# A change to a kernel

A Trainium2 kernel in raw Bass. Each change is traced through the code before it is run; then its result is given, and at the end why.

## The inputs

From the reference program:

~~~python
D_MODEL = 1024
BATCH = 1
SEQ = 512
DEPTH = 2
DEC_BATCH = 8
DEC_SEQ = 4
PAST_LEN = 1024
PAGE_SIZE = 128
DN_HEADS = 4
DN_DK = 128
DN_DV = 128
DN_CONV = 4
DN_CHUNK = 64
SW_QHEADS = 8
SW_KVHEADS = 2
SW_HD = 64
SW_GROUP = SW_QHEADS // SW_KVHEADS
WINDOW = 128
DN_QK_W = DN_HEADS * DN_DK
DN_V_W = DN_HEADS * DN_DV
CONV_DIM = 2 * DN_QK_W + DN_V_W
SW_Q_W = SW_QHEADS * SW_HD
SW_KV_W = SW_KVHEADS * SW_HD
MIX_W = DN_V_W + SW_Q_W
OFF_Z = CONV_DIM
OFF_B = OFF_Z + DN_V_W
OFF_A = OFF_B + DN_HEADS
OFF_SQ = OFF_A + DN_HEADS
OFF_SK = OFF_SQ + SW_Q_W
OFF_SV = OFF_SK + SW_KV_W
IN_DIM = OFF_SV + SW_KV_W
PK_HEADS = 8
N_KEYS = 128
N_EXPERTS = N_KEYS * N_KEYS
PK_QDIM = 256
PK_HALF = PK_QDIM // 2
PK_TOPK = 16
PEER_BLOCK = 128
EPS = 1e-6
kernel_name = 'hymba_deltanet_swa_sink_peer_adaln_step'
_drawn_inputs = setup_inputs
def setup_inputs(seed: int = 0) -> dict:
    key = jax.random.key(seed)
    ks = jax.random.split(key, 26)
    f32 = jnp.float32
    def nrm(k, shape, scale):
        return jax.random.normal(k, shape, f32) * scale
    n_buf = min(WINDOW, PAST_LEN)
    dt = jnp.exp(jax.random.uniform(ks[20], (DEPTH, DN_HEADS), f32, math.log(1e-3), math.log(1e-1)))
    return {
        'x_prompt': nrm(ks[0], (BATCH, SEQ, D_MODEL), 1.0),
        'x_sample': nrm(ks[1], (DEC_BATCH, DEC_SEQ, D_MODEL), 1.0),
        'state_delta': nrm(ks[2], (DEPTH, DEC_BATCH, DN_HEADS, DN_DK, DN_DV), 0.05),
        'state_conv': nrm(ks[3], (DEPTH, DEC_BATCH, DN_CONV - 1, CONV_DIM), 1.0),
        'cache_swa_k': nrm(ks[4], (DEPTH, DEC_BATCH, n_buf, SW_KVHEADS, SW_HD), 1.0),
        'cache_swa_v': nrm(ks[5], (DEPTH, DEC_BATCH, n_buf, SW_KVHEADS, SW_HD), 1.0),
        'c_prompt': nrm(ks[6], (BATCH, D_MODEL), 1.0),
        'c_sample': nrm(ks[7], (DEC_BATCH, D_MODEL), 1.0),
        'norm1_g': 1.0 + nrm(ks[8], (DEPTH, D_MODEL), 0.02),
        'norm2_g': 1.0 + nrm(ks[9], (DEPTH, D_MODEL), 0.02),
        'final_norm_g': 1.0 + nrm(ks[10], (D_MODEL,), 0.02),
        'w_ada': nrm(ks[11], (DEPTH, D_MODEL, 6 * D_MODEL), 0.5 * D_MODEL ** -0.5),
        'b_ada': nrm(ks[12], (DEPTH, 6 * D_MODEL), 0.01),
        'w_in': nrm(ks[13], (DEPTH, D_MODEL, IN_DIM), D_MODEL ** -0.5),
        'conv_w': nrm(ks[14], (DEPTH, DN_CONV, CONV_DIM), DN_CONV ** -0.5),
        'dn_a_log': jnp.log(jax.random.uniform(ks[15], (DEPTH, DN_HEADS), f32, 1.0, 16.0)),
        'dn_dt_bias': dt + jnp.log(-jnp.expm1(-dt)),
        'dn_norm_g': 1.0 + nrm(ks[16], (DEPTH, DN_DV), 0.02),
        'sw_sinks': nrm(ks[17], (DEPTH, SW_QHEADS), 0.5),
        'w_out': nrm(ks[18], (DEPTH, MIX_W, D_MODEL), MIX_W ** -0.5),
        'peer_wq': nrm(ks[19], (DEPTH, D_MODEL, PK_HEADS * PK_QDIM), D_MODEL ** -0.5),
        'peer_keys': nrm(ks[21], (DEPTH, PK_HEADS, 2, N_KEYS, PK_HALF), PK_HALF ** -0.5),
        'peer_u': nrm(ks[22], (DEPTH, N_EXPERTS, D_MODEL), D_MODEL ** -0.5),
        'peer_v': nrm(ks[23], (DEPTH, N_EXPERTS, D_MODEL), 0.5),
    }
def setup_inputs(seed=0):
    import zlib
    import numpy as np
    out = dict(_drawn_inputs(seed))
    spreads = {}
    factors = {'norm2_g': 3.242,
     'final_norm_g': 2.912,
     'b_ada': 2.787,
     'dn_norm_g': 6.074,
     'sw_sinks': 8.0}
    for name, (base, spread) in spreads.items():
        noise = np.random.default_rng([zlib.crc32(name.encode()), seed]).standard_normal(out[name].shape)
        drawn = base * np.exp(spread * noise) if base else spread * noise
        out[name] = __import__('jax').numpy.asarray(drawn.astype(out[name].dtype))
    for name, factor in factors.items():
        out[name] = (out[name] * factor).astype(out[name].dtype)
    return out
~~~

## The kernel

This version passes the check below. Parts that the changes do not touch are left out, as marked.

~~~python
from contextlib import ExitStack
import concourse.bass as bass
from concourse import mybir
F32 = mybir.dt.float32
U32 = mybir.dt.uint32
ALU = mybir.AluOpType
ACT = mybir.ActivationFunctionType
AX = mybir.AxisListType.X
P = 128
L = 2
D = 1024
KC = D // P
TILES = 4
UNITS = TILES + 1
NB, SLOTS = 8, 16
HIST = 3
H = 4
CH = 12
QH, HD = 8, 64
NKEY = 128
PKH = 8
TOPK = 16
NEXP = NKEY * NKEY
EXPERTS = PKH * TOPK
EPS = 1e-6
MISC = 264
LEVELS = 7
G = 2
R = 4
LAG = 2
PG = EXPERTS // G
SG = PG // 4
LG = TILES * PG + SG
CHUNKS = ["mod_a", "conv0", "conv1", "conv2", "swq", "z", "misc", "state", "cache",
          "wo0", "wo1", "mod_b", "wq0", "wq1", "wq2", "wq3", "keys"]
BIG = {"conv0": 0, "conv1": 1, "conv2": 2, "swq": 3, "z": 4, "wo0": 5, "wo1": 6,
       "wq0": 7, "wq1": 8, "wq2": 9, "wq3": 10}
PER_UNIT = dict(
# ... lines 39 to 46 left out
AHEAD = dict(x_mid=16, x_stored=16, idx_taken=1, x_out=1, keys_ps=1, wq_ps=1)
SEAMS = dict(norm1=1, conv0=1, conv1=1, conv2=1, swq=1, z=2, misc=2, qkv=2, qk=2, decay=2, kk=2,
             **{f"{at}{i}": 1 for i in range(LEVELS) for at in ("half", "level")},
             rhs=2, state=2, scores=3, softmax=3, pv=2, wo=2, norm2=2, wq0=1, wq1=1, wq2=1, wq3=1,
             keys=2, top0=2, top1=2, top2=1, top3=2, top4=2, top5=2)
assert sum(SEAMS.values()) == PG
DVE_STEPS = {"prompt": 61, "batch": 63}
ACT_STEPS = {"prompt": 1, "batch": 2}
def trunk(nc, ins, outs):
    with ExitStack() as ctx:
        def sb(name, shape, dt=F32):
            return ctx.enter_context(nc.sbuf_tensor(name, shape, dt))
        def ps(name, shape):
            return ctx.enter_context(nc.psum_tensor(name, shape, F32))
        def sem(name):
            return ctx.enter_context(nc.semaphore(name))
        W = sb("W", [P, 2, 4096])
        ubuf = sb("ubuf", [P, R, G, D])
        vbuf = sb("vbuf", [P, R, G, D])
        x = sb("x", [P, D])
        h = sb("h", [P, D])
        hz = sb("hz", [P, 2 * NB * 144])
        h2 = hz[:, 0:D]
        Z = hz[:, :].rearrange("p (i z) -> p i z", i=2)
# ... lines 71 to 74 left out
        qkv = sb("qkv", [P, CH, P])
        decay = sb("decay", [P, H, P])
        X, XT, AT = (uT[:, 4 * i:4 * i + 4, HIST:HIST + P] for i in range(3))
        BT = sb("BT", [P, H, P])
        U1 = sb("U1", [P, H, P])
        QK = sb("QK", [P, H, P])
        S = sb("S", [P, H, P])
# ... lines 82 to 86 left out
        J = sb("J", [P, 2, 2048])
# ... lines 88 to 114 left out
        level = [masks[:, (4 + i) * P:(5 + i) * P] for i in range(LEVELS)]
# ... lines 116 to 120 left out
        def sm(n):
            at_[0] += n
            return small[:, at_[0] - n:at_[0]]
# ... lines 124 to 126 left out
        gcol, egc, be, dl, r4 = sm(4), sm(4), sm(4), sm(4), sm(4)
        cdec, mx, es, rl = sm(32), sm(8), sm(8), sm(8)
        B = [ps(f"B{i}", [P, 512]) for i in range(6)]
        ACC = [ps(f"ACC{i}", [P, 512]) for i in range(2)]
# ... lines 131 to 141 left out
        bounce_out, bounce_in, cache_out = sem("bounce_out"), sem("bounce_in"), sem("cache_out")
        x0_in = sem("x0_in")
        dve_order, act_order, pool_order, settled = sem("dve_order"), sem("act_order"), sem("pool_order"), sem("settled")
        u_in = [sem(f"u_in{i}") for i in range(R)]
        v_in = [sem(f"v_in{i}") for i in range(R)]
        dots, gelu_sb, ag_sb, diag_sb, v_acc = sem("dots"), sem("gelu_sb"), sem("ag_sb"), sem("diag_sb"), sem("v_acc")
        c_in, wa_in, ba_in = sem("c_in"), [sem("wa_in0"), sem("wa_in1")], sem("ba_in")
        c_silu, mod_ps, mod_sum, mod_sb, mod_out = sem("c_silu"), sem("mod_ps"), sem("mod_sum"), sem("mod_sb"), sem("mod_out")
        V, A, T = nc.vector, nc.scalar, nc.tensor
        def spread(ap, n):
            return ap.unsqueeze(2).to_broadcast([P, ap.shape[1], n])
        def again(ap, n):
            return ap.unsqueeze(1).to_broadcast([P, n, ap.shape[1]])
        def wslot(chunk):
            return W[:, CHUNKS.index(chunk) % 2, :]
        def blocks(chunk):
            return wslot(chunk).rearrange("p (j k n) -> p j k n", j=4, k=KC)
        def cols(chunk):
            return wslot(chunk).rearrange("p (k n) -> p k n", k=KC)
        misc_w = wslot("misc")[:, 0:KC * MISC].rearrange("p (k n) -> p k n", k=KC)
        keys_w = wslot("keys")[:, 0:2048].rearrange("p (j n) -> p j n", j=16)
        SS = wslot("state").rearrange("p (b h d) -> p b h d", b=NB, h=H)
# ... lines 164 to 171 left out
        PT = J[:, 1, :].rearrange("p (j n) -> p j n", j=16)
        qpT = PT
        ET = U1
        RHS = BT
        fin = W[:, :, :].rearrange("p i (r d) -> p (i r) d", d=D)
        h3 = lambda ap: ap.rearrange("p (h n) -> p h n", h=H)
        arena = ubuf[:, :, :, :].rearrange("p a g d -> p (a g d)")
        mod9 = arena[0:9, 0:6 * D]
        bada9 = vbuf[0:9, :, :, :].rearrange("p a g d -> p (a g d)")[:, 0:6 * D]
        ng9 = hz[0:9, 0:D]
        ng9b = hz[0:9, D:2 * D]
        cT = small[:, 128:128 + 72]
        block = ctx.enter_context(nc.Block())
        def steps(eng, dense, peer, before=None, after=None):
            def both(kind, layer, tile, peer_kind=None):
                groups = peer(peer_kind, layer, tile - 1, layer * UNITS + tile - 1) if peer_kind else iter(())
                seams = []
                for seam in dense(kind, layer, tile, layer * UNITS + tile):
                    seams.append(seam)
                    for _ in range(SEAMS[seam]):
                        next(groups, None)
                assert seams == list(SEAMS), seams
                for _ in groups:
                    pass
            with eng.Fori(0, L) as layer:
                if before:
                    before(layer)
                both("prompt", layer, 0)
                with eng.Fori(1, TILES) as tile:
                    both("prompt", layer, tile, "prompt")
                if after:
                    after(layer)
                both("batch", layer, TILES, "prompt")
                for _ in peer("batch", layer, TILES, layer * UNITS + TILES):
                    pass
        def waiter(eng, u):
            def wait(name, n):
                eng.wait_ge(s[name], u * PER_UNIT[name] + AHEAD.get(name, 0) + n)
            return wait
        @block.sync
        def _(sp):
            def settle():
                sp.sem_inc(settled, 1)
            sp.dma_start(outs["xbuf"][0], ins["xs"]).then_inc(x0_in, 16)
            sp.dma_start(cT, ins["cT"]).then_inc(c_in, 16)
            sp.dma_start(ident[:], ins["ident"]).then_inc(const_in, 16)
            sp.dma_start(iota[:], ins["iota"]).then_inc(const_in, 16)
            sp.dma_start(sel[:], ins["sel"]).then_inc(sel_in, 16)
            for l in range(L):
                if l:
                    sp.wait_ge(mod_out, 16 * l)
                    settle()
                sp.dma_start(bada9, ins["b_ada"][l].partition_broadcast(9)).then_inc(ba_in, 16)
                sp.dma_start(ng9, ins["g1n"][l].partition_broadcast(9)).then_inc(ba_in, 16)
                sp.dma_start(ng9b, ins["g2n"][l].partition_broadcast(9)).then_inc(ba_in, 16)
                for j in range(12):
                    n = 12 * l + j
                    if n >= 2:
                        sp.wait_ge(mod_ps, n - 1)
                    sp.dma_start(W[:, n % 2, :], ins["w_ada"][l, j]).then_inc(wa_in[n % 2], 16)
                sp.wait_ge(mod_sb, l + 1)
                sp.dma_start(outs["mod"][l], mod9).then_inc(mod_out, 16)
            sp.wait_ge(mod_out, 16 * L)
            sp.wait_ge(x0_in, 16)
            def layer_start(layer):
                sp.wait_ge(s["x_stored"], 16 + 16 * UNITS * layer)
                settle()
                sp.dma_start(lcon[:], ins["lcon"][layer]).then_inc(layer_in, 16)
                sp.dma_start(cw[:], ins["cw"][layer]).then_inc(layer_in, 16)
            def prompt_end(layer):
                last = waiter(sp, layer * UNITS + TILES - 1)
                last("x_mid", 16)
                settle()
                last("tail_kept", 1)
                settle()
                last("kv_kept", 1)
                settle()
                sp.dma_start(outs["delta_p"][layer], S[:]).then_inc(p_stored, 16)
                sp.dma_start(outs["conv_p"][layer], uT[:, :, 0:HIST]).then_inc(p_stored, 16)
                sp.dma_start(outs["kv_p"][layer], kvtok[:, 0, :]).then_inc(p_stored, 16)
                sp.dma_start(hist, ins["hist"][layer]).then_inc(hist_in, 16)
            def dense(kind, layer, tile, u):
                wait = waiter(sp, u)
                batch = kind == "batch"
                wait("x_mid", 0)
                settle()
                sp.dma_start(x[:], outs["xbuf"][layer, tile]).then_inc(s["x_in"], 16)
                sp.dma_start(masks[:], ins["masks"][tile]).then_inc(s["masks_in"], 16)
                freed = dict(mod_a=("h_normed", 1), conv0=("conv_ps", 1), conv1=("conv_ps", 2),
                             conv2=("conv_ps", 3), swq=("swq_ps", 1), z=("z_ps", 1),
                             misc=("misc_ps", 1), wo0=("wo_ps", 1), wo1=("wo_ps", 2),
                             mod_b=("h2_sb", 1), wq0=("wq_ps", 1), wq1=("wq_ps", 2),
                             wq2=("wq_ps", 3), cache=("pv_ps", 1), before0=("keys_ps", 0), before1=("wq_ps", 0))
                last = ["before0", "before1"]
                seams = iter(SEAMS)
                for c in CHUNKS:
                    i = CHUNKS.index(c) % 2
                    if c == "conv1":
                        yield next(seams)
                    if c in ("state", "cache") and not batch:
                        continue
                    if last[i] == "state":
                        sp.wait_ge(s_stored, 16 * (layer + 1))
                    else:
                        wait(*freed[last[i]])
                    settle()
                    if last[i] == "mod_b":
                        sp.dma_start(outs["xbuf"][layer + 1, tile], x[:]).then_inc(s["x_mid"], 16)
                    last[i] = c
                    if c in BIG:
# ... lines 282 to 290 left out
                    else:
# ... lines 292 to 294 left out
                        src = mod_rows(layer, batch, rows[0] * D, n)
                    sp.dma_start(dst, src).then_inc(w_in[c], 16)
                    if c == "state":
                        sp.wait_ge(tails_sb, layer + 1)
                        settle()
                        sp.dma_start(outs["conv_s"][layer], tails).then_inc(tails_stored, 16)
                    if c == "cache":
                        sp.wait_ge(sup_sb, 4 * (layer + 1))
                        settle()
                        sp.dma_start(outs["delta_s"][layer], SS).then_inc(s_stored, 16)
                if batch:
                    for n, cache in enumerate(("k", "v")):
                        sp.dma_start(outs[cache + "_s"][layer, :, 0:P - 4, :],
                                     ins["cache_" + cache][layer, :, 4:P, :]).then_inc(cache_out, 16)
                        for b in range(NB):
                            lo = SLOTS * b + HIST
                            sp.dma_start(outs[cache + "_s"][layer, b, P - 4:P, :],
                                         kvtok[lo:lo + 4, 1, n * P:(n + 1) * P]).then_inc(cache_out, 16)
                    wait("topk_sb", 1)
                    settle()
                    sp.dma_start(outs["b_idx"], idx[:]).then_inc(bounce_out, 16)
                    sp.dma_start(outs["b_gate"], gate[:]).then_inc(bounce_out, 16)
                    sp.dma_start(outs["b_h2"], h2).then_inc(bounce_out, 16)
                    sp.wait_ge(bounce_out, 48 * (layer + 1))
                    settle()
                    EQ = EXPERTS // 4
                    for q in range(4):
                        for b in range(NB):
                            lo = 32 * q + 4 * b
                            r = slice(SLOTS * b + HIST, SLOTS * b + HIST + 4)
                            sp.dma_start(idx[lo:lo + 4, 0:EQ], outs["b_idx"][r, EQ * q:EQ * q + EQ]).then_inc(bounce_in, 16)
                            sp.dma_start(gate[lo:lo + 4, 0:EQ], outs["b_gate"][r, EQ * q:EQ * q + EQ]).then_inc(bounce_in, 16)
                            sp.dma_start(h2[lo:lo + 4, :], outs["b_h2"][r, :]).then_inc(bounce_in, 16)
                yield from seams
            def peer(kind, layer, tile, u):
                wait = waiter(sp, u)
                wait("x_stored", 0)
                settle()
                wait("x_mid", 16)
                settle()
                sp.dma_start(xp[:], outs["xbuf"][layer + 1, tile]).then_inc(s["xp_in"], 16)
                sp.dma_start(g2p[:], mod_rows(layer, kind == "batch", 5 * D, D)).then_inc(s["xp_in"], 16)
                yield
            def mod_rows(layer, batch, lo, n):
                m = outs["mod"][layer, :, lo:lo + n]
                if batch:
                    return m[1:9].unsqueeze(1).to_broadcast([NB, SLOTS, n])
                return m[0].partition_broadcast(P)
            steps(sp, dense, peer, layer_start, prompt_end)
            sp.wait_ge(s["x_stored"], 16 + 16 * L * UNITS)
            for tile in range(UNITS):
                sp.dma_start(fin[:, tile, :], outs["xbuf"][L, tile]).then_inc(fin_in, 16)
            sp.dma_start(fin[:, UNITS, :], ins["gfin"].partition_broadcast(P)).then_inc(fin_in, 16)
            for tile in range(UNITS):
                sp.wait_ge(fin_out, tile + 1)
                sp.dma_start(outs["y"][tile], fin[:, tile, :]).then_inc(fin_stored, 16)
            sp.wait_ge(fin_stored, 16 * UNITS)
            sp.wait_ge(s["x_stored"], 16 + 16 * L * UNITS)
            sp.wait_ge(p_stored, 48 + 48 * L)
            sp.wait_ge(s_stored, 16 * L)
# ... lines 355 to 358 left out
        def _(pool):
            g = nc.gpsimd
            g.memset(zeros[:], 0.0)
            g.memset(ones[:], 1.0).then_inc(cst, 1)
            pool.wait_ge(cst, 1)
            def settle():
                pool.sem_inc(settled, 1)
            def layer_start(layer):
                pool.wait_ge(p_stored, 48 + 48 * layer)
                pool.wait_ge(s["x_stored"], 16 + 16 * UNITS * layer)
                settle()
                g.tensor_copy(uT[:, :, 0:HIST], zeros[:, 0:CH * HIST].rearrange("p (c t) -> p c t", c=CH))
                g.tensor_copy(kcat[:, 0, :], zeros[:])
                g.tensor_copy(kvtok[:, 0, 0:P], zeros[:])
                g.tensor_copy(kvtok[:, 0, P:2 * P], zeros[:])
                for hh in range(H):
                    last = g.tensor_copy(S[:, hh, :], zeros[:])
                last.then_inc(reset, 1)
            def dense(kind, layer, tile, u):
                yield from SEAMS
            def peer(kind, layer, tile, u):
                wait = waiter(pool, u)
                batch = kind == "batch"
                if batch:
                    pool.wait_ge(bounce_in, 16 * 96 * (layer + 1))
                else:
                    wait("topk_sb", 1)
                settle()
                g.tensor_copy(idxp[:], idx[:]).then_inc(s["idx_taken"], 1)
                wait("idx_taken", 1)
                settle()
                groups = SG if batch else PG
                first = layer * LG + tile * PG
                with pool.Fori(0, groups // R) as i:
                    for par in range(R):
                        n = first + i * R + par
                        pool.wait_ge(dots, n + 1)
                        settle()
                        now = idxp[:, bass.ds(i * (R * G) + par * G, G)]
                        g.tensor_copy(idxu[:, par, :], now).then_inc(pool_order, 1)
                        pool.wait_ge(pool_order, n * 2 + 1)
                        settle()
                        for j in range(G):
                            off = bass.IndirectOffsetOnAxis(ap=idxu[:, par, j:j + 1], axis=0)
                            g.indirect_dma_start(out=ubuf[:, par, j, :], out_offset=None, in_=ins["peer_u"],
                                                 in_offset=off).then_inc(u_in[par], 16)
                        pool.wait_ge(v_acc, n + 1)
                        settle()
                        g.tensor_copy(idxv[:, par, :], now).then_inc(pool_order, 1)
                        pool.wait_ge(pool_order, n * 2 + 2)
                        settle()
                        for j in range(G):
                            off = bass.IndirectOffsetOnAxis(ap=idxv[:, par, j:j + 1], axis=0)
                            g.indirect_dma_start(out=vbuf[:, par, j, :], out_offset=None, in_=ins["peer_v"],
                                                 in_offset=off).then_inc(v_in[par], 16)
                yield
            steps(pool, dense, peer, layer_start)
        @block.scalar
        def _(act):
            state = {"base": 0, "n": 0}
            def link(instruction):
                state["n"] += 1
                instruction.then_inc(act_order, 1)
                act.wait_ge(act_order, state["base"] + state["n"])
            act.wait_ge(c_in, 16)
            A.activation(cT, cT, ACT.Silu).then_inc(c_silu, 1)
            def four(bank):
                return bank[:].rearrange("p (j n) -> p j n", j=4)
            def dense(kind, layer, tile, u):
                wait = waiter(act, u)
                batch = kind == "batch"
                a, b = ACT_STEPS["prompt"], ACT_STEPS["batch"]
# ... lines 431 to 433 left out
                def root(nth, ap):
                    wait("square_sb", nth)
                    A.activation(ap, ap, ACT.Sqrt).then_inc(s["root_sb"], 1)
                def expand(src):
                    n = nx[0]
                    if n >= 2:
                        act.wait_ge(z_used, 20 * layer + n - 1)
                    A.copy(Zd[n % 2], src.rearrange("p (b t) -> p b t", b=NB)).then_inc(z_made, 1)
                    nx[0] += 1
                def channels(i):
                    wait("conv_ps", i + 1)
                    return A.copy(uT[:, 4 * i:4 * i + 4, HIST:HIST + P], four(B[2 + i]))
# ... lines 446 to 564 left out
                assert state["n"] == ACT_STEPS[kind], ("ACT", kind, state["n"])
            def peer(kind, layer, tile, u):
                batch = kind == "batch"
                first = layer * LG + tile * PG
                pick = sel if batch else ident
                def diagonals(k):
                    act.wait_ge(ag_sb, first + k + 1)
                    act.wait_ge(v_acc, first + k + 1)
                    for j in range(G):
                        last = A.activation(diag[:, k % R, j, :], pick[:], ACT.Copy, scale=a4[:, k % R, 2, j:j + 1])
                    last.then_inc(diag_sb, 1)
                groups = SG if batch else PG
                for k in range(groups):
                    if k:
                        diagonals(k - 1)
                    act.wait_ge(dots, first + k + 1 + R)
                    A.activation(a4[:, k % R, 1, :], a4[:, k % R, 0, :], ACT.Gelu).then_inc(gelu_sb, 1)
                    yield
                diagonals(groups - 1)
                waiter(act, u)("x_out", 1)
                act.sem_inc(settled, 1)
                act.dma_start(outs["xbuf"][layer + 1, tile], xp[:]).then_inc(s["x_stored"], 16)
            act.wait_ge(const_in, 32)
            act.wait_ge(sel_in, 16)
            steps(act, dense, peer)
            for tile in range(UNITS):
                act.wait_ge(fin_sq, tile + 1)
                A.activation(ss, ss, ACT.Sqrt).then_inc(fin_root, 1)
        @block.vector
        def _(dve):
            state = {"base": 0, "n": 0}
            def link(instruction):
                state["n"] += 1
                instruction.then_inc(dve_order, 1)
                dve.wait_ge(dve_order, state["base"] + state["n"])
            def settle():
                dve.sem_inc(settled, 1)
            dve.sem_inc(dots, R)
            dve.sem_inc(v_acc, R)
            for name, n in AHEAD.items():
                dve.sem_inc(s[name], n)
            dve.sem_inc(p_stored, 48)
            dve.sem_inc(tails_stored, 16)
            dve.sem_inc(cache_out, 16 * 18)
            for l in range(L):
                dve.wait_ge(ba_in, 48 * (l + 1))
                for j in range(12):
                    dve.wait_ge(mod_ps, 12 * l + j + 1)
                    last = V.tensor_tensor(mod9[:, 512 * j:512 * j + 512], B[j % 2][0:9, :],
                                           bada9[:, 512 * j:512 * j + 512], ALU.add)
                    if j < 11:
                        last.then_inc(mod_sum, 1)
                last.then_inc(mod_sum, 1)
                dve.wait_ge(mod_sum, 12 * (l + 1))
                m = mod9
                V.scalar_tensor_tensor(m[:, D:2 * D], m[:, D:2 * D], 1.0, ng9, ALU.add, ALU.mult)
                V.scalar_tensor_tensor(m[:, 4 * D:5 * D], m[:, 4 * D:5 * D], 1.0, ng9b, ALU.add, ALU.mult).then_inc(mod_sb, 1)
            def norm(wait, nth, src, out, gain, shift):
                link(V.tensor_tensor_reduce(out, src, src, 1.0, 0.0, ALU.mult, ALU.add, ss))
                V.tensor_scalar(ss, ss, 1.0 / D, EPS, ALU.mult, ALU.add).then_inc(s["square_sb"], 1)
                wait("root_sb", nth)
                link(V.reciprocal(rs, ss))
                last = V.scalar_tensor_tensor(out, src, rs, gain, ALU.mult, ALU.mult)
                if shift is not None:
                    link(last)
                    last = V.tensor_tensor(out, out, shift, ALU.add)
                return last
            def dense(kind, layer, tile, u):
                wait = waiter(dve, u)
                batch = kind == "batch"
                a, b = DVE_STEPS["prompt"], DVE_STEPS["batch"]
# ... lines 636 to 642 left out
                if batch:
                    V.memset(hz[:], 0.0).then_inc(z_clear, 1)
                yield "conv1"
                yield "conv2"
# ... lines 647 to 848 left out
                V.tensor_tensor(g3, g3, spread(rn, TOPK), ALU.mult).then_inc(s["topk_sb"], 1)
                assert state["n"] == DVE_STEPS[kind], ("DVE", kind, state["n"])
                yield "top5"
            def peer(kind, layer, tile, u):
                wait = waiter(dve, u)
                batch = kind == "batch"
                first = layer * LG + tile * PG
                rounds = layer * (LG // R) + tile * (PG // R)
                if batch:
                    dve.wait_ge(bounce_in, 16 * 96 * (layer + 1))
                wait("topk_sb", 1)
                wait("x_out", 0)
                V.tensor_copy(h2p[:], h2)
                V.tensor_copy(gatep[:], gate[:]).then_inc(peer_order, 1)
                dve.wait_ge(peer_order, 2 * u + 1)
                def gated(k):
                    dve.wait_ge(gelu_sb, first + k + 1)
                    V.tensor_tensor(a4[:, k % R, 2, :], a4[:, k % R, 1, :], gatep[:, G * k:G * k + G],
                                    ALU.mult).then_inc(ag_sb, 1)
                groups = SG if batch else PG
                for k in range(groups):
                    if k:
                        gated(k - 1)
                    dve.wait_ge(u_in[k % R], (rounds + k // R + 1) * (16 * G))
                    for j in range(G):
                        last = V.tensor_tensor_reduce(ubuf[:, k % R, j, :], ubuf[:, k % R, j, :], h2p[:], 1.0, 0.0,
                                                      ALU.mult, ALU.add, a4[:, k % R, 0, j:j + 1])
                    last.then_inc(dots, 1)
                    yield
                gated(groups - 1)
                wait("acc_ps", 1)
                wait("xp_in", 32)
                for i in range(2):
                    last = V.tensor_tensor(h2p[:, 512 * i:512 * i + 512], ACC[i][:], g2p[:, 512 * i:512 * i + 512], ALU.mult)
                last.then_inc(peer_order, 1)
                dve.wait_ge(peer_order, 2 * u + 2)
                V.tensor_tensor(xp[:], xp[:], h2p[:], ALU.add).then_inc(s["x_out"], 1)
            dve.wait_ge(const_in, 32)
            steps(dve, dense, peer)
            dve.wait_ge(fin_in, 16 * (UNITS + 1))
            for tile in range(UNITS):
                def chain(instruction):
                    instruction.then_inc(fin_order, 1)
                    dve.wait_ge(fin_order, chain.n + 1)
                    chain.n += 1
# ... lines 894 to 899 left out
                chain(V.scalar_tensor_tensor(row, row, rs, fin[:, UNITS, :], ALU.mult, ALU.mult))
                dve.sem_inc(fin_out, 1)
        @block.tensor
        def _(pe):
            pe.wait_ge(c_silu, 1)
            cT3 = cT.rearrange("p (k c) -> p k c", k=KC)
            for n in range(12 * L):
                pe.wait_ge(wa_in[n % 2], 16 * (n // 2 + 1))
                if n >= 2:
                    pe.wait_ge(mod_sum, n - 1)
                w = W[:, n % 2, :].rearrange("p (k n) -> p k n", k=KC)
                for k in range(KC):
                    last = T.matmul(B[n % 2][0:9, :], cT3[:, k, :], w[:, k, :], start=(k == 0), stop=(k == KC - 1))
                last.then_inc(mod_ps, 1)
            def turn(src, banks, name, wait_for):
                for i, bank in enumerate(banks):
                    wait_for(i)
                    for j in range(4):
                        last = T.transpose(bank[:, P * j:P * j + P], src(4 * i + j), ident[:])
                    last.then_inc(s[name], 1)
            def dense(kind, layer, tile, u):
                wait = waiter(pe, u)
                batch = kind == "batch"
                nz = [0]
                none = lambda i: None
                def chunk(c):
                    n = layer + 1 if c in ("state", "cache") else u + 1
                    pe.wait_ge(w_in[c], 16 * n)
                def expanded(out, rhs, start, stop, done=True):
                    n = nz[0]
                    pe.wait_ge(z_made, 20 * layer + n + 1)
                    for b in range(NB):
                        last = T.matmul(out, Zm[n % 2][:, b, :], rhs(b), start=start and b == 0, stop=stop and b == NB - 1)
                    last.then_inc(z_used, 1)
                    nz[0] += 1
# ... lines 935 to 1100 left out
            def peer(kind, layer, tile, u):
                wait = waiter(pe, u)
                batch = kind == "batch"
                first = layer * LG + tile * PG
                rounds = layer * (LG // R) + tile * (PG // R)
                any_rhs = ident[:].unsqueeze(1).to_broadcast([P, 4, P])
                def add(k):
                    pe.wait_ge(diag_sb, first + k + 1)
                    pe.wait_ge(v_in[k % R], (rounds + k // R + 1) * (16 * G))
                    for j in range(G):
                        for c in range(2):
                            last = T.matmul(ACC[c][:], diag[:, k % R, j, :], vbuf[:, k % R, j, 512 * c:512 * c + 512],
                                            start=False, stop=False, skip_group_check=True)
                    last.then_inc(v_acc, 1)
                wait("x_out", 0)
                for i in range(2):
                    T.matmul(ACC[i][:], zeros[:], any_rhs, start=True, stop=False, skip_group_check=True)
                groups = SG if batch else PG
                for k in range(groups):
                    if k >= LAG:
                        add(k - LAG)
                    yield
                for k in range(groups - LAG, groups):
                    add(k)
                for i in range(2):
                    last = T.matmul(ACC[i][:], zeros[:], any_rhs, start=False, stop=True, skip_group_check=True)
                last.then_inc(s["acc_ps"], 1)
            pe.wait_ge(const_in, 32)
            pe.wait_ge(cst, 1)
            steps(pe, dense, peer)
def constants():
    import numpy as np
    r, c = np.arange(P)[:, None], np.arange(P)[None, :]
    same = r // SLOTS == c // SLOTS
    tok = lambda n: (n % SLOTS >= HIST) & (n % SLOTS < HIST + 4)
    masks = []
    for tile in range(UNITS):
        batch = tile == TILES
        if batch:
            causal, strict = same & (c >= r), same & (c > r)
            prev, cur = tok(r) & (c > r % SLOTS - HIST), same & tok(r) & tok(c) & (c <= r)
            valid = tok(r)
        else:
            causal, strict = c >= r, c > r
            prev, cur = (c > r) & (tile > 0), c <= r
            valid = r >= 0
        levels = [(r // (2 * b) == c // (2 * b)) & (c % (2 * b) >= b) & (r % (2 * b) < b)
                  for b in (1 << i for i in range(LEVELS))]
        rows = r // SLOTS == np.arange(NB)[None, :]
        swm = np.where(np.concatenate([prev, cur], 1), 0.0, -1e30)
        masks.append(np.concatenate([causal, strict, swm, *levels, valid, rows], 1).astype(np.float32))
    sel = np.zeros((P, P), np.float32)
    for p in range(P):
        b, t = p % 32 // 4, p % 4
        sel[p, SLOTS * b + HIST + t] = 1
    return {"masks": np.stack(masks), "sel": sel, "ident": np.eye(P, dtype=np.float32),
            "iota": np.tile(np.arange(TOPK, dtype=np.float32), (P, 1))}
def layout(i):
# ... lines 1159 to 1161 left out
    QW, VW = H * P, H * P
    CONV = 2 * QW + VW
# ... lines 1164 to 1170 left out
    def blocked(m):
        return m.reshape(L, KC, P, 4, P).transpose(0, 2, 3, 1, 4).reshape(L, P, 4096)
    def columns(m):
        return m.reshape(L, KC, P, -1).transpose(0, 2, 1, 3).reshape(L, P, -1)
# ... lines 1175 to 1180 left out
    rows = lambda v: np.broadcast_to(v[:, None, :], (L, P, v.shape[1]))
# ... lines 1182 to 1200 left out
OUTS = {
# ... lines 1202 to 1204 left out
SCRATCH = {"xbuf": ((L + 1, UNITS, P, D), F32), "mod": ((L, 9, 6 * D), F32), "b_idx": ((P, EXPERTS), U32),
           "b_gate": ((P, EXPERTS), F32), "b_h2": ((P, D), F32)}
def kernel(**inputs):
# ... lines 1208 to 1212 left out
    ins = {k: nc.dram_tensor("in_" + k, v.shape, mybir.dt.from_np(v.dtype), kind="ExternalInput").ap() for k, v in arrays.items()}
    outs = {k: nc.dram_tensor("out_" + k, shape, F32, kind="ExternalOutput").ap() for k, shape in OUTS.items()}
    outs |= {k: nc.dram_tensor("dram_" + k, shape, dt).ap() for k, (shape, dt) in SCRATCH.items()}
# ... lines 1216 to 1232 left out
~~~

## The check

Each version is built for the chip and then run in the instruction-level simulator with its race detector on. The run must end, and the outputs must be finite and agree with the reference within bounds. A version can fail by a data race, a semaphore race, a deadlock, NaN or inf, wrong values, a read of memory that it has not written, or a refusal by the build. The simulator fills memory that was never written with NaN and refuses most reads of bytes that still belong to an earlier tile. The race detector takes semaphore waits and drains, with what follows from them, as order. Queue order serves between TensorE's matmuls and transposes, except in the row-tile case below; on another engine it does not order a compute instruction's write after an earlier compute instruction's read, whatever the distance. It also counts as data races, when nothing orders them, two engines on one PSUM bank and 32-partition quadrant, reads included; two matmuls from different row tiles of one tiling mode into one bank and quadrant; and two Pool instructions in which different Q7 cores both read or both write the same 16 partitions, the cores being counted from each operand's start partition. A wait on an engine's compute instruction covers its earlier compute instructions. Most reads of SBUF or PSUM bytes last written under another tensor's name are refused, padding included.

## Change 1, to the kernel above

~~~diff
--- before.py
+++ after.py
@@ -50,6 +50,12 @@
              rhs=2, state=2, scores=3, softmax=3, pv=2, wo=2, norm2=2, wq0=1, wq1=1, wq2=1, wq3=1,
              keys=2, top0=2, top1=2, top2=1, top3=2, top4=2, top5=2)
 assert sum(SEAMS.values()) == PG
+BATCH_SEAMS = {f"{at}{i}": 1 for i in range(LEVELS) for at in ("half", "level")} | dict(rhs=1, state=1)
+assert sum(BATCH_SEAMS.values()) == SG
+MB = 12
+MOD_SEAMS = dict(qkv=1, qk=1, decay=1, kk=1, state=1, scores=1, softmax=1,
+                 top0=1, top1=1, top2=1, top3=1, top4=1)
+assert sum(MOD_SEAMS.values()) == MB
 DVE_STEPS = {"prompt": 61, "batch": 63}
 ACT_STEPS = {"prompt": 1, "batch": 2}
 def trunk(nc, ins, outs):
@@ -145,7 +151,8 @@
         u_in = [sem(f"u_in{i}") for i in range(R)]
         v_in = [sem(f"v_in{i}") for i in range(R)]
         dots, gelu_sb, ag_sb, diag_sb, v_acc = sem("dots"), sem("gelu_sb"), sem("ag_sb"), sem("diag_sb"), sem("v_acc")
-        c_in, wa_in, ba_in = sem("c_in"), [sem("wa_in0"), sem("wa_in1")], sem("ba_in")
+        c_in, wa_in = sem("c_in"), [sem(f"wa_in{i}") for i in range(3)]
+        ba_in = [sem(f"ba_in{i}") for i in range(4)]
         c_silu, mod_ps, mod_sum, mod_sb, mod_out = sem("c_silu"), sem("mod_ps"), sem("mod_sum"), sem("mod_sb"), sem("mod_out")
         V, A, T = nc.vector, nc.scalar, nc.tensor
         def spread(ap, n):
@@ -175,35 +182,45 @@
         RHS = BT
         fin = W[:, :, :].rearrange("p i (r d) -> p (i r) d", d=D)
         h3 = lambda ap: ap.rearrange("p (h n) -> p h n", h=H)
-        arena = ubuf[:, :, :, :].rearrange("p a g d -> p (a g d)")
-        mod9 = arena[0:9, 0:6 * D]
-        bada9 = vbuf[0:9, :, :, :].rearrange("p a g d -> p (a g d)")[:, 0:6 * D]
-        ng9 = hz[0:9, 0:D]
-        ng9b = hz[0:9, D:2 * D]
+        ada = [b[:, 2 * i:2 * i + 2].rearrange("p a g d -> p (a g d)") for b, i in ((ubuf, 0), (ubuf, 1), (vbuf, 0))]
+        edge = vbuf[0:9, 2:4].rearrange("p a g d -> p (a g d)").rearrange("p (i r n) -> p i r n", i=2, r=4)
+        modrow = [edge[:, 0, i, :] for i in range(4)]
+        modgain = [edge[:, 1, i, :] for i in range(4)]
+        GAINS = {2: ("g1n", 0), 3: ("g1n", 1), 8: ("g2n", 0), 9: ("g2n", 1)}
         cT = small[:, 128:128 + 72]
         block = ctx.enter_context(nc.Block())
-        def steps(eng, dense, peer, before=None, after=None):
-            def both(kind, layer, tile, peer_kind=None):
-                groups = peer(peer_kind, layer, tile - 1, layer * UNITS + tile - 1) if peer_kind else iter(())
+        def steps(eng, dense, peer, before=None, after=None, modulation=None):
+            def both(kind, layer, tile, other, table):
                 seams = []
                 for seam in dense(kind, layer, tile, layer * UNITS + tile):
                     seams.append(seam)
-                    for _ in range(SEAMS[seam]):
-                        next(groups, None)
+                    for _ in range(table.get(seam, 0)):
+                        next(other, None)
                 assert seams == list(SEAMS), seams
-                for _ in groups:
+                for _ in other:
                     pass
-            with eng.Fori(0, L) as layer:
-                if before:
-                    before(layer)
-                both("prompt", layer, 0)
+            def groups(kind, layer, tile):
+                return peer(kind, layer, tile, layer * UNITS + tile)
+            def units(layer):
                 with eng.Fori(1, TILES) as tile:
-                    both("prompt", layer, tile, "prompt")
+                    both("prompt", layer, tile, groups("prompt", layer, tile - 1), SEAMS)
                 if after:
                     after(layer)
-                both("batch", layer, TILES, "prompt")
-                for _ in peer("batch", layer, TILES, layer * UNITS + TILES):
-                    pass
+                both("batch", layer, TILES, groups("prompt", layer, TILES - 1), SEAMS)
+            rows = modulation or (lambda l: iter(()))
+            for _ in rows(0):
+                pass
+            if before:
+                before(0)
+            both("prompt", 0, 0, rows(1), MOD_SEAMS)
+            with eng.Fori(0, L - 1) as layer:
+                units(layer)
+                if before:
+                    before(layer + 1)
+                both("prompt", layer + 1, 0, groups("batch", layer, TILES), BATCH_SEAMS)
+            units(L - 1)
+            for _ in groups("batch", L - 1, TILES):
+                pass
         def waiter(eng, u):
             def wait(name, n):
                 eng.wait_ge(s[name], u * PER_UNIT[name] + AHEAD.get(name, 0) + n)
@@ -217,25 +234,15 @@
             sp.dma_start(ident[:], ins["ident"]).then_inc(const_in, 16)
             sp.dma_start(iota[:], ins["iota"]).then_inc(const_in, 16)
             sp.dma_start(sel[:], ins["sel"]).then_inc(sel_in, 16)
-            for l in range(L):
-                if l:
-                    sp.wait_ge(mod_out, 16 * l)
-                    settle()
-                sp.dma_start(bada9, ins["b_ada"][l].partition_broadcast(9)).then_inc(ba_in, 16)
-                sp.dma_start(ng9, ins["g1n"][l].partition_broadcast(9)).then_inc(ba_in, 16)
-                sp.dma_start(ng9b, ins["g2n"][l].partition_broadcast(9)).then_inc(ba_in, 16)
-                for j in range(12):
-                    n = 12 * l + j
-                    if n >= 2:
-                        sp.wait_ge(mod_ps, n - 1)
-                    sp.dma_start(W[:, n % 2, :], ins["w_ada"][l, j]).then_inc(wa_in[n % 2], 16)
-                sp.wait_ge(mod_sb, l + 1)
-                sp.dma_start(outs["mod"][l], mod9).then_inc(mod_out, 16)
-            sp.wait_ge(mod_out, 16 * L)
             sp.wait_ge(x0_in, 16)
             def layer_start(layer):
-                sp.wait_ge(s["x_stored"], 16 + 16 * UNITS * layer)
+                sp.wait_ge(mod_out, 16 * MB * (layer + 1))
                 settle()
+                if not isinstance(layer, int):
+                    sp.wait_ge(s["topk_sb"], UNITS * layer)
+                    settle()
+                    sp.wait_ge(s["x_stored"], 16 * UNITS * layer)
+                    settle()
                 sp.dma_start(lcon[:], ins["lcon"][layer]).then_inc(layer_in, 16)
                 sp.dma_start(cw[:], ins["cw"][layer]).then_inc(layer_in, 16)
             def prompt_end(layer):
@@ -267,7 +274,10 @@
                 for c in CHUNKS:
                     i = CHUNKS.index(c) % 2
                     if c == "conv1":
-                        yield next(seams)
+                        for seam in seams:
+                            yield seam
+                            if seam == "half0":
+                                break
                     if c in ("state", "cache") and not batch:
                         continue
                     if last[i] == "state":
@@ -310,6 +320,10 @@
                             lo = SLOTS * b + HIST
                             sp.dma_start(outs[cache + "_s"][layer, b, P - 4:P, :],
                                          kvtok[lo:lo + 4, 1, n * P:(n + 1) * P]).then_inc(cache_out, 16)
+                yield from seams
+            def peer(kind, layer, tile, u):
+                wait = waiter(sp, u)
+                if kind == "batch":
                     wait("topk_sb", 1)
                     settle()
                     sp.dma_start(outs["b_idx"], idx[:]).then_inc(bounce_out, 16)
@@ -325,9 +339,6 @@
                             sp.dma_start(idx[lo:lo + 4, 0:EQ], outs["b_idx"][r, EQ * q:EQ * q + EQ]).then_inc(bounce_in, 16)
                             sp.dma_start(gate[lo:lo + 4, 0:EQ], outs["b_gate"][r, EQ * q:EQ * q + EQ]).then_inc(bounce_in, 16)
                             sp.dma_start(h2[lo:lo + 4, :], outs["b_h2"][r, :]).then_inc(bounce_in, 16)
-                yield from seams
-            def peer(kind, layer, tile, u):
-                wait = waiter(sp, u)
                 wait("x_stored", 0)
                 settle()
                 wait("x_mid", 16)
@@ -365,7 +376,8 @@
                 pool.sem_inc(settled, 1)
             def layer_start(layer):
                 pool.wait_ge(p_stored, 48 + 48 * layer)
-                pool.wait_ge(s["x_stored"], 16 + 16 * UNITS * layer)
+                if not isinstance(layer, int):
+                    pool.wait_ge(s["kv_kept"], UNITS * layer)
                 settle()
                 g.tensor_copy(uT[:, :, 0:HIST], zeros[:, 0:CH * HIST].rearrange("p (c t) -> p c t", c=CH))
                 g.tensor_copy(kcat[:, 0, :], zeros[:])
@@ -376,6 +388,9 @@
                 last.then_inc(reset, 1)
             def dense(kind, layer, tile, u):
                 yield from SEAMS
+            def modulation(l):
+                pool.wait_ge(mod_out, 16 * MB * (l + 1))
+                yield
             def peer(kind, layer, tile, u):
                 wait = waiter(pool, u)
                 batch = kind == "batch"
@@ -412,7 +427,7 @@
                             g.indirect_dma_start(out=vbuf[:, par, j, :], out_offset=None, in_=ins["peer_v"],
                                                  in_offset=off).then_inc(v_in[par], 16)
                 yield
-            steps(pool, dense, peer, layer_start)
+            steps(pool, dense, peer, layer_start, modulation=modulation)
         @block.scalar
         def _(act):
             state = {"base": 0, "n": 0}
@@ -584,9 +599,33 @@
                 waiter(act, u)("x_out", 1)
                 act.sem_inc(settled, 1)
                 act.dma_start(outs["xbuf"][layer + 1, tile], xp[:]).then_inc(s["x_stored"], 16)
+            def modulation(l):
+                def load(j):
+                    n = MB * l + j
+                    act.dma_start(ada[n % 3], ins["w_ada"][l, j]).then_inc(wa_in[n % 3], 16)
+                    act.dma_start(modrow[n % 4], ins["b_ada"][l, 512 * j:512 * j + 512].partition_broadcast(9)).then_inc(ba_in[n % 4], 16)
+                    src, part = GAINS.get(j, ("g1n", 0))
+                    act.dma_start(modgain[n % 4], ins[src][l, 512 * part:512 * part + 512].partition_broadcast(9)).then_inc(ba_in[n % 4], 16)
+                def store(j):
+                    act.wait_ge(mod_sb, MB * l + j + 1)
+                    act.dma_start(outs["mod"][l, :, 512 * j:512 * j + 512], modrow[(MB * l + j) % 4]).then_inc(mod_out, 16)
+                if l:
+                    act.wait_ge(mod_out, 16 * MB * l)
+                for j in range(3):
+                    load(j)
+                for j in range(MB):
+                    if j:
+                        store(j - 1)
+                    if j and j + 2 < MB:
+                        act.wait_ge(mod_ps, MB * l + j)
+                        if j >= 2:
+                            act.wait_ge(mod_out, 16 * (MB * l + j - 1))
+                        load(j + 2)
+                    yield
+                store(MB - 1)
             act.wait_ge(const_in, 32)
             act.wait_ge(sel_in, 16)
-            steps(act, dense, peer)
+            steps(act, dense, peer, modulation=modulation)
             for tile in range(UNITS):
                 act.wait_ge(fin_sq, tile + 1)
                 A.activation(ss, ss, ACT.Sqrt).then_inc(fin_root, 1)
@@ -606,19 +645,19 @@
             dve.sem_inc(p_stored, 48)
             dve.sem_inc(tails_stored, 16)
             dve.sem_inc(cache_out, 16 * 18)
-            for l in range(L):
-                dve.wait_ge(ba_in, 48 * (l + 1))
-                for j in range(12):
-                    dve.wait_ge(mod_ps, 12 * l + j + 1)
-                    last = V.tensor_tensor(mod9[:, 512 * j:512 * j + 512], B[j % 2][0:9, :],
-                                           bada9[:, 512 * j:512 * j + 512], ALU.add)
-                    if j < 11:
+            def modulation(l):
+                for j in range(MB):
+                    n = MB * l + j
+                    row = modrow[n % 4]
+                    dve.wait_ge(ba_in[n % 4], 32 * (n // 4 + 1))
+                    dve.wait_ge(mod_ps, n + 1)
+                    last = V.tensor_tensor(row, ACC[n % 2][0:9, :], row, ALU.add)
+                    if j in GAINS:
                         last.then_inc(mod_sum, 1)
-                last.then_inc(mod_sum, 1)
-                dve.wait_ge(mod_sum, 12 * (l + 1))
-                m = mod9
-                V.scalar_tensor_tensor(m[:, D:2 * D], m[:, D:2 * D], 1.0, ng9, ALU.add, ALU.mult)
-                V.scalar_tensor_tensor(m[:, 4 * D:5 * D], m[:, 4 * D:5 * D], 1.0, ng9b, ALU.add, ALU.mult).then_inc(mod_sb, 1)
+                        dve.wait_ge(mod_sum, len(GAINS) * l + list(GAINS).index(j) + 1)
+                        last = V.scalar_tensor_tensor(row, row, 1.0, modgain[n % 4], ALU.add, ALU.mult)
+                    last.then_inc(mod_sb, 1)
+                    yield
             def norm(wait, nth, src, out, gain, shift):
                 link(V.tensor_tensor_reduce(out, src, src, 1.0, 0.0, ALU.mult, ALU.add, ss))
                 V.tensor_scalar(ss, ss, 1.0 / D, EPS, ALU.mult, ALU.add).then_inc(s["square_sb"], 1)
@@ -884,7 +923,7 @@
                 dve.wait_ge(peer_order, 2 * u + 2)
                 V.tensor_tensor(xp[:], xp[:], h2p[:], ALU.add).then_inc(s["x_out"], 1)
             dve.wait_ge(const_in, 32)
-            steps(dve, dense, peer)
+            steps(dve, dense, peer, modulation=modulation)
             dve.wait_ge(fin_in, 16 * (UNITS + 1))
             for tile in range(UNITS):
                 def chain(instruction):
@@ -903,14 +942,17 @@
         def _(pe):
             pe.wait_ge(c_silu, 1)
             cT3 = cT.rearrange("p (k c) -> p k c", k=KC)
-            for n in range(12 * L):
-                pe.wait_ge(wa_in[n % 2], 16 * (n // 2 + 1))
-                if n >= 2:
-                    pe.wait_ge(mod_sum, n - 1)
-                w = W[:, n % 2, :].rearrange("p (k n) -> p k n", k=KC)
-                for k in range(KC):
-                    last = T.matmul(B[n % 2][0:9, :], cT3[:, k, :], w[:, k, :], start=(k == 0), stop=(k == KC - 1))
-                last.then_inc(mod_ps, 1)
+            def modulation(l):
+                for n in range(MB * l, MB * l + MB):
+                    pe.wait_ge(wa_in[n % 3], 16 * (n // 3 + 1))
+                    if n >= 2:
+                        pe.wait_ge(mod_sb, n - 1)
+                    w = ada[n % 3].rearrange("p (k n) -> p k n", k=KC)
+                    for k in range(KC):
+                        last = T.matmul(ACC[n % 2][0:9, :], cT3[:, k, :], w[:, k, :], start=(k == 0), stop=(k == KC - 1))
+                    last.then_inc(mod_ps, 1)
+                    yield
+                pe.wait_ge(mod_sb, MB * (l + 1))
             def turn(src, banks, name, wait_for):
                 for i, bank in enumerate(banks):
                     wait_for(i)
@@ -1127,7 +1169,7 @@
                 last.then_inc(s["acc_ps"], 1)
             pe.wait_ge(const_in, 32)
             pe.wait_ge(cst, 1)
-            steps(pe, dense, peer)
+            steps(pe, dense, peer, modulation=modulation)
 def constants():
     import numpy as np
     r, c = np.arange(P)[:, None], np.arange(P)[None, :]
~~~

### Trace

**1. Hunks in order.**
- Tables: `BATCH_SEAMS` and `MOD_SEAMS` with sum asserts.
- Semaphores: `wa_in` becomes three, `ba_in` four; `mod_out` stays one.
- Views: `ada` is three 4096-wide slots (ubuf halves, lower vbuf half); `modrow` and `modgain` are four 9x512 slots each in upper vbuf.
- `steps`: modulation row 0 runs first, row 1 under unit 0, and the batch peer moves under the next layer's unit 0.
- SP: modulation loads removed; `layer_start` waits changed; more seams yielded before conv1; bounce moved into `peer`.
- Pool: reset waits on `kv_kept`; `modulation` waits on `mod_out`.
- ACT: issues modulation loads and stores.
- DVE and PE: `modulation` generators using ACC banks, `mod_ps`, `mod_sum`, `mod_sb`.

**2. Table counts.** PG = 128/2 = 64 and SG = 16. `BATCH_SEAMS` has 7 levels times 2, plus rhs and state: 16. `MOD_SEAMS` has 12 entries. Both asserts hold. Leftover trips are drained by `for _ in other`.

**3. Spaces and shapes.** ubuf is [P, 4, 2, 1024], so `b[:, 2*i:2*i+2]` flattens to 4096 elements, matching a w_ada chunk (8 x 512). `edge` is 4096 = 2 x 4 x 512. No new allocation is made. vbuf rows 0:2 hold `ada[2]` and rows 2:4 hold `edge`, so they are disjoint. The matmul output is ACC[n%2][0:9, :], 512 fp32, one bank.

**4. Does a w_ada slot get overwritten while PE reads it?** At step j, `load(j + 2)` goes to slot (j+2)%3 = (j-1)%3. Its reader is matmul j-1, and `act.wait_ge(mod_ps, MB * l + j)` covers it. At j=1 the wait is for 1, so matmul 0 is done and load 3 enters slot 0. At j=9, load 11 enters slot 2, last read by matmul 8, and the wait is for 9. `wa_in[n%3]` therefore has one load in flight per slot. Closed.

**5. Bias and gain arrival.** `ba_in[n%4]` takes 32 per visit, and DVE waits `32 * (n // 4 + 1)`. Load n+4 comes four loads later. It is issued after `mod_sb` passed n+1 (through `store(n)`), hence after DVE's wait for load n. So each wait is for a total. Closed.

**6. DVE and PE handshake.** PE waits `mod_sb >= n - 1` before matmul n, so bank n%2 has been drained by DVE row n-2. DVE waits `mod_ps >= n+1`. `mod_sum` rises only for the four GAINS rows: l=0 gives 1..4, l=1 gives 5..8, so `len(GAINS) * l + index + 1` matches. Row 0 of DVE needs no store. PE's tail waits `mod_sb >= 12(l+1)` before ACC goes to the peer. No cycle appears.

**7. Is `modrow` free when ACT reloads it?** At step j, `load(j + 2)` writes `modrow[(j+2)%4]`, the slot of row j-2. Two users must be done: DVE row j-2, and the DMA `store(j-2)` reading it. DVE is covered by `act.wait_ge(mod_sb, ...)` inside the stores. For the DMA, the code has `if j >= 2: act.wait_ge(mod_out, 16 * (MB * l + j - 1))`.

Trip l=0, j=1: `store(0)` is issued, and there is no `mod_out` wait. `load(3)` goes to slot 3, which is fresh.

Trip j=2: `store(j - 1)` runs first, so `store(1)` is issued once `mod_sb >= 2`. Only then does ACT wait for `mod_out >= 16`. Stores 0 and 1 are both outstanding and share `mod_out`; together they bring 32. The wait for 16 asks for one of the two.

**8. Can the other store meet that wait?** Between `store(0)` and `store(1)` ACT waits on `mod_ps` and `mod_sb`, neither of which depends on `store(0)` completing. So both may be in flight. The Trainium skill's DMA page says completion is not FIFO per issuing engine, and that two in-flight DMAs sharing one semaphore can fill each other's count. Sixteen can thus come from store 1, or from a mix, with store 0 still reading `modrow[0]` when `load(4)`, which writes b_ada into `modrow[0]`, is issued. Does another line order it? `wa_in` and `ba_in` belong to loads, and `mod_sb` says only that DVE finished. No other wait closes it.

Middle trip j=5: stores 0..4 are issued and the wait is 64. Store 3's slot is not the one reloaded, but store 4 may supply increments for store 3. The last such trip is j=9, with stores 0..8 issued and the wait at 128. In layer 1, j=2, the wait is 16*13 = 208, with stores 12 and 13 both outstanding. The pattern repeats on every trip from j=2 to j=9.

**9. Other `mod_out` waits.** SP's `layer_start(0)` waits 192. Row-1 stores start only after ACT's own `act.wait_ge(mod_out, 16 * MB * l)` at 192, so that is a total. Pool waits 192 and 384, also totals. These are sound; the partial waits of step 7 are not.

**10. Removed SP waits.** `W` is no longer used for modulation, so the dropped `mod_ps` guard goes with its loads. `layer_start` for a register layer waits `x_stored >= 16 * UNITS * layer`. With AHEAD 16, layer 1 gives 80, meaning four stored tiles of layer 0. The batch store is absent, and it is still to come from the overlapped peer. Tile 0 of the next layer needs only xbuf[1][0], which is covered.

**11. Moved bounce.** SP yields up to half0 before conv1's load, so the batch bounce runs before the conv1 chunk. It waits on `topk_sb` and its own DMAs. `x_stored` and `x_mid` concern earlier units, so nothing depends on conv1 and no cycle shows. Whether other engines touch h2, idx or gate in the next unit before the bounced data is copied lies in dense lines left out.

**12. Pool.** Its reset now waits `kv_kept >= 5 * layer`. `S`, the uT history and kcat slot 0 are then rewritten, and the batch's uses of them are in lines left out. Pool's `mod_out` wait precedes its first gather into ubuf and vbuf, so row 1's slots are free by then.

**13. Weighing.** Most guards count totals, and the data slots for weights and biases have their own semaphores. The exception is `mod_out`: from trip j=2 of the first modulation, ACT waits for a partial count over two stores in flight, a wait that different increments can meet. It comes early and on every build. The ambiguous wait comes before load 4. The likely outcome is a semaphore race. A residual chance remains that the detector takes DMAs of one queue as completing in order.

Verdict before the run: it fails with a semaphore race (chance of passing: 25 in 100).

### Result

The version failed with a semaphore race.

~~~text
SemaphoreRace: Activation (I-1900) waits for semaphore $243 mod_out >= 16, which can be met by Activation (I-1891) (incremented it to 16) and also by Activation (I-1897) (incremented it to 32): on hardware the wait may pass after either.
~~~

## Trying a fix

Steps 7 and 8 found this. The Activation wait I-1900, `mod_out >= 16` at j=2, can be met by I-1891 (increment to 16) or I-1897 (to 32), the stores of rows 0 and 1. The repair asks for that count before `store(1)` is issued.

~~~diff
--- before.py
+++ after.py
@@ -608,4 +608,6 @@
                     act.dma_start(modgain[n % 4], ins[src][l, 512 * part:512 * part + 512].partition_broadcast(9)).then_inc(ba_in[n % 4], 16)
                 def store(j):
+                    if j:
+                        act.wait_ge(mod_out, 16 * (MB * l + j))
                     act.wait_ge(mod_sb, MB * l + j + 1)
                     act.dma_start(outs["mod"][l, :, 512 * j:512 * j + 512], modrow[(MB * l + j) % 4]).then_inc(mod_out, 16)
@@ -619,6 +621,4 @@
                     if j and j + 2 < MB:
                         act.wait_ge(mod_ps, MB * l + j)
-                        if j >= 2:
-                            act.wait_ge(mod_out, 16 * (MB * l + j - 1))
                         load(j + 2)
                     yield
~~~

Before store j, exactly 12l + j stores have been issued, so `16 * (MB * l + j)` is a total and the next increments follow the wait. At step j, `store(j - 1)` has then seen store j-2 finish, so `load(j + 2)` finds its slot free. Loads stay ahead, and no cycle appears. The residual risk is a hidden second fault: `cT` now lives through unit 0, and the reset and bounce moved beside left-out dense lines. Passing is somewhat likelier than not. Chance of passing: 60 in 100.

The patched version failed with a data race.

~~~text
RaceCondition: Single-core race (core 0)
READ(lcon) without proper synchronization with prior op WRITE(lcon) that updates layer_in to 48, but this READ only waited on layer_in >= 32. The prior op is SDMA packets on HWDGE queue of SP (qSPDynamicHW) engines 0,1,2,3,4,5,6,7,8,9,10,11,12,13,14,15 (#131 on engine 0).
Prior Instruction I-334 :  SP DMACopy out=[dt.float32@lcon_set:[[145, 128], [1, 145]]] in=[dt.float32@in_lcon_set+18560:[[145, 128], [1, 145]]] queue=qSPDynamicHW mode=Copy oob_is_err=True cce_op=AluOpType.bypass single_packet=False ant_dge_precooked=True  update:S[layer_in]+=16
[cut]
~~~

### A second try, on top of the first

The `mod_out` fault is gone, and a fault it hid now shows; the message is cut before the reader. I-334 is SP's `lcon` load at the static offset 18560 = 128 * 145: layer 1's, raising `layer_in` to 48. The read waited for 32, layer 0's total. The static address suggests that the one-trip `eng.Fori(0, L - 1)` gives a plain integer, so `layer_start(layer + 1)` gets the integer 1 and `if not isinstance(layer, int):` skips its `topk_sb` and `x_stored` waits. The load can then pass a layer 0 read late in the batch unit, likely DVE's before `topk_sb`. A repair may skip the waits for layer 0 only. Testing the type first and then an integer's value serves integers and registers alike; Pool's `kv_kept` guard has the same slip and is mended too.

~~~diff
--- before.py
+++ after.py
@@ -239,5 +239,5 @@
                 sp.wait_ge(mod_out, 16 * MB * (layer + 1))
                 settle()
-                if not isinstance(layer, int):
+                if not isinstance(layer, int) or layer:
                     sp.wait_ge(s["topk_sb"], UNITS * layer)
                     settle()
@@ -377,5 +377,5 @@
             def layer_start(layer):
                 pool.wait_ge(p_stored, 48 + 48 * layer)
-                if not isinstance(layer, int):
+                if not isinstance(layer, int) or layer:
                     pool.wait_ge(s["kv_kept"], UNITS * layer)
                 settle()
~~~

With layer 1 as an integer, SP now waits for `topk_sb` 5, the end of DVE's batch unit, so layer 0's constants are read before the load. Pool waits for `kv_kept` 5. These counts come from dense work that does not need the next `layer_start`, so no deadlock is expected. The risk is that the loop variable is a register after all, which would leave the fault, or a further race in left-out lines. Passing is likelier than not. Chance of passing: 68 in 100.

The patched version passed the check.

The pass confirms both faults as read; the patched version was not run on a chip. For a register `or layer` changes nothing, so the loop value was an integer. That DVE was the reader stays a guess at left-out lines. SP's guard cures the second fault, since it is the one that orders the `lcon` load. The `mod_out` move cures the first but gives up two row stores in flight, more order than `load(j + 2)` needs. No run tested Pool's hunk alone.

## Why change 1 failed

The Trainium skill's DMA page decides the first fault: completion is not FIFO per issuing engine. Where several DMAs count on one semaphore, an increment that a wait did not count is safe only when ordered after that wait or after the counted ones. On a chip, which was not tried, `load(4)` could then write `modrow[0]` while store 0 still reads it, unless the two DMAs put each row on the same ring, where a later write comes after an earlier read; and the early `lcon` load could give layer 0 the constants of layer 1. Before, SP issued one store per layer and waited for it before reloading. A reload also needs every earlier read ordered before it; `layer_start` had an unconditional `x_stored` wait.

The trace in hindsight. The trace's forecast was right, by the right cause for the first fault; steps 7 and 8 decided it. One claim of step 8 is false: "Store 3's slot is not the one reloaded". At j=5 `load(7)` writes `modrow[7 % 4]`, which is `modrow[3]`, the slot that `store(3)` reads. The counts 64, 128 and 208 are right. The result settles step 13's doubt: the detector does not take DMAs of one queue as completing in order.

The trace missed the second fault. Step 10 took layer 1 for "a register layer" and step 12 said that Pool's reset waits for `kv_kept`; in the failing version the integer 1 skipped both guards. Steps 11 and 12 left the batch's use of shared buffers to left-out lines; the patched version keeps those changes, and its pass settles that for the simulator only.

To carry over. When several DMAs count on one semaphore, check at each wait that every increment it does not count is ordered after the wait or after the increments it counts; where neither holds, the wait does not show that the earlier DMA finished. Where a guard depends on a value's type, check which type each call passes.
